# Attention scores as float32r high/low products: block-diagonal K ring, Q/K evacuation shared by ACT and DVE, carry copy removed

A Trainium2 kernel in raw Bass, reviewed for correctness before it was run.

## The reference

~~~python
import math
import jax, jax.numpy as jnp
from jax import lax
import numpy as np
D_MODEL = 1024
BATCH = 1
SEQ = 2048
DEPTH = 1
HEAD_DIM = 64
ATTN_GROUPS = ((128, 1), (512, 4), (2048, 16))
N_ATTN_GROUPS = len(ATTN_GROUPS)
HEADS_PER_GROUP = 8
N_ATTN_HEADS = N_ATTN_GROUPS * HEADS_PER_GROUP
ATTN_OUT_WIDTH = HEADS_PER_GROUP * HEAD_DIM
QKV_WIDTH = 3 * N_ATTN_HEADS * HEAD_DIM
BLOCK = 128
REL_BUCKETS = 32
REL_MAX_DIST = 2048
SSM_WIDTH = D_MODEL // 2
SSM_GROUP = 16
SSM_GROUPS = SSM_WIDTH // SSM_GROUP
SSM_STATE = 64
IN_WIDTH = QKV_WIDTH + SSM_WIDTH + 2 * D_MODEL
N_EXPERTS = 32
TOP_K = 4
D_FF = D_MODEL
SWIGLU_LIMIT = 7.0
SWIGLU_ALPHA = 1.702
EPS = 1e-6
kernel_name = "hybrid_dilated_attn_s5_moe_block"
def rms_norm(x, g):
    xf = x.astype(jnp.float32)
    y = xf * lax.rsqrt(jnp.mean(xf * xf, axis=-1, keepdims=True) + EPS) * g.astype(jnp.float32)
    return y.astype(x.dtype)
def head_rms_norm(t, g):
    tf = t.astype(jnp.float32)
    return tf * lax.rsqrt(jnp.mean(tf * tf, axis=-1, keepdims=True) + EPS) * g.astype(jnp.float32)[:, None, :]
def rel_bucket_np(dist):
    max_exact = REL_BUCKETS // 2
    d = np.maximum(dist, 1).astype(np.float32)
    large = max_exact + (np.log(d / max_exact) / math.log(REL_MAX_DIST / max_exact)
                         * (REL_BUCKETS - max_exact)).astype(np.int32)
    large = np.minimum(large, REL_BUCKETS - 1)
    return np.where(dist < max_exact, dist, large).astype(np.int32)
def dilated_window_attention(q, k, v, bias_table, window, dilation):
    b, s, h, dh = q.shape
    span = window // dilation
    L = s // dilation
    blk = min(BLOCK, L)
    nblk = -(-L // blk)
    Lp = nblk * blk
    def to_blocks(t):
        t = t.reshape(b, L, dilation, h, dh).transpose(0, 2, 1, 3, 4).reshape(b * dilation, L, h, dh)
        t = jnp.pad(t, ((0, 0), (0, Lp - L), (0, 0), (0, 0)))
        return t.reshape(b * dilation, nblk, blk, h, dh)
    def with_prev(t):
        prev = jnp.pad(t, ((0, 0), (1, 0), (0, 0), (0, 0), (0, 0)))[:, :-1]
        return jnp.concatenate([prev, t], axis=2)
    qb = to_blocks(q)
    kc = with_prev(to_blocks(k))
    vc = with_prev(to_blocks(v))
    qi = np.arange(blk)[:, None]
    ki = np.arange(2 * blk)[None, :]
    steps = qi + blk - ki
    band = (steps >= 0) & (steps <= span)
    key_pos = np.arange(nblk)[:, None] * blk - blk + np.arange(2 * blk)[None, :]
    mask = band[None] & (key_pos >= 0)[:, None, :]
    bucket = rel_bucket_np(np.clip(steps, 0, None) * dilation)
    bias = jnp.transpose(bias_table[bucket], (2, 0, 1)).astype(jnp.float32)
    logits = jnp.einsum('nbqhd,nbkhd->nbhqk', qb, kc) + bias
    logits = jnp.where(mask[None, :, None], logits, -jnp.inf)
    m = jnp.max(logits, axis=-1, keepdims=True)
    p = jnp.exp(logits - m)
    den = jnp.sum(p, axis=-1)
    o = jnp.einsum('nbhqk,nbkhd->nbqhd', p, vc) / jnp.transpose(den, (0, 1, 3, 2))[..., None]
    lse = jnp.transpose(m[..., 0] + jnp.log(den), (0, 1, 3, 2))
    o = o.reshape(b, dilation, Lp, h, dh)[:, :, :L].transpose(0, 2, 1, 3, 4).reshape(b, s, h, dh)
    lse = lse.reshape(b, dilation, Lp, h)[:, :, :L].transpose(0, 2, 1, 3).reshape(b, s, h)
    return o, lse
def s5_ssm(u, a_re, a_im, log_dt, b_re, b_im, c_re, c_im, d_skip):
    bsz, s, _ = u.shape
    uf = u.astype(jnp.float32).reshape(bsz, s, SSM_GROUPS, SSM_GROUP)
    lam = lax.complex(a_re.astype(jnp.float32), a_im.astype(jnp.float32))
    dt = jnp.exp(log_dt.astype(jnp.float32))[:, None]
    a_bar = jnp.exp(lam * dt)
    b_mat = lax.complex(b_re.astype(jnp.float32), b_im.astype(jnp.float32))
    b_bar = ((a_bar - 1.0) / lam)[..., None] * b_mat
    bu = jnp.einsum('bsgc,gnc->bsgn', uf.astype(jnp.complex64), b_bar)
    a_full = jnp.broadcast_to(a_bar, bu.shape)
    def combine(earlier, later):
        a1, b1 = earlier
        a2, b2 = later
        return a2 * a1, a2 * b1 + b2
    _, states = lax.associative_scan(combine, (a_full, bu), axis=1)
    c_mat = lax.complex(c_re.astype(jnp.float32), c_im.astype(jnp.float32))
    y = jnp.einsum('bsgn,gcn->bsgc', states, c_mat).real
    y = y + d_skip.astype(jnp.float32).reshape(SSM_GROUPS, SSM_GROUP) * uf
    return y.reshape(bsz, s, SSM_WIDTH).astype(u.dtype)
def moe_ffn(h, w_router, b_router, w_gu, b_gu, w_down, b_down):
    b, s, d = h.shape
    t = h.reshape(-1, d)
    logits = (t @ w_router + b_router).astype(jnp.float32)
    top_v, top_i = lax.top_k(logits, TOP_K)
    gates = jax.nn.softmax(top_v, axis=-1)
    flat_e = top_i.reshape(-1)
    order = jnp.argsort(flat_e)
    e_sorted = flat_e[order]
    tok = order // TOP_K
    xs = t[tok]
    sizes = jnp.bincount(flat_e, length=N_EXPERTS).astype(jnp.int32)
    gu = lax.ragged_dot(xs, w_gu, sizes) + b_gu[e_sorted]
    x_glu = jnp.minimum(gu[:, :D_FF], SWIGLU_LIMIT)
    x_lin = jnp.clip(gu[:, D_FF:], -SWIGLU_LIMIT, SWIGLU_LIMIT)
    act = x_glu * jax.nn.sigmoid(SWIGLU_ALPHA * x_glu) * (x_lin + 1.0)
    out = lax.ragged_dot(act, w_down, sizes) + b_down[e_sorted]
    out = out * gates.reshape(-1)[order][:, None].astype(out.dtype)
    y = jnp.zeros_like(t).at[tok].add(out)
    return y.reshape(b, s, d)
def setup_inputs(seed: int = 0) -> dict:
    key = jax.random.key(seed)
    ks = jax.random.split(key, 26)
    f32 = jnp.float32
    L = DEPTH
    nrm = lambda k, shape, scale: jax.random.normal(k, shape, f32) * scale
    n_idx = jnp.arange(SSM_STATE, dtype=f32)
    return {
        "x": nrm(ks[0], (BATCH, SEQ, D_MODEL), 1.0),
        "g_mix": 1.0 + nrm(ks[1], (L, D_MODEL), 0.02),
        "w_in": nrm(ks[2], (L, D_MODEL, IN_WIDTH), D_MODEL ** -0.5),
        "q_gain": 1.0 + nrm(ks[3], (L, N_ATTN_GROUPS, HEAD_DIM), 0.02),
        "k_gain": 1.0 + nrm(ks[4], (L, N_ATTN_GROUPS, HEAD_DIM), 0.02),
        "rel_bias": nrm(ks[5], (REL_BUCKETS, N_ATTN_HEADS), 0.5),
        "ssm_a_re": -0.5 + nrm(ks[6], (L, SSM_GROUPS, SSM_STATE), 0.01),
        "ssm_a_im": math.pi * n_idx + nrm(ks[7], (L, SSM_GROUPS, SSM_STATE), 0.01),
        "ssm_log_dt": jax.random.uniform(ks[8], (L, SSM_GROUPS), f32, math.log(1e-3), math.log(1e-1)),
        "ssm_b_re": nrm(ks[9], (L, SSM_GROUPS, SSM_STATE, SSM_GROUP), (2 * SSM_GROUP) ** -0.5),
        "ssm_b_im": nrm(ks[10], (L, SSM_GROUPS, SSM_STATE, SSM_GROUP), (2 * SSM_GROUP) ** -0.5),
        "ssm_c_re": nrm(ks[11], (L, SSM_GROUPS, SSM_GROUP, SSM_STATE), (2 * SSM_STATE) ** -0.5),
        "ssm_c_im": nrm(ks[12], (L, SSM_GROUPS, SSM_GROUP, SSM_STATE), (2 * SSM_STATE) ** -0.5),
        "ssm_d": nrm(ks[13], (L, SSM_WIDTH), 1.0),
        "w_glu": nrm(ks[14], (L, SSM_WIDTH, SSM_WIDTH), SSM_WIDTH ** -0.5),
        "b_glu": nrm(ks[15], (L, SSM_WIDTH), 0.01),
        "w_attn_proj": nrm(ks[16], (L, ATTN_OUT_WIDTH, D_MODEL), ATTN_OUT_WIDTH ** -0.5),
        "w_ssm_proj": nrm(ks[17], (L, SSM_WIDTH, D_MODEL), SSM_WIDTH ** -0.5),
        "w_out": nrm(ks[18], (L, D_MODEL, D_MODEL), D_MODEL ** -0.5),
        "g_ffn": 1.0 + nrm(ks[19], (L, D_MODEL), 0.02),
        "w_router": nrm(ks[20], (L, D_MODEL, N_EXPERTS), D_MODEL ** -0.5),
        "b_router": nrm(ks[21], (L, N_EXPERTS), 0.01),
        "w_gate_up": nrm(ks[22], (L, N_EXPERTS, D_MODEL, 2 * D_FF), D_MODEL ** -0.5),
        "b_gate_up": nrm(ks[23], (L, N_EXPERTS, 2 * D_FF), 0.01),
        "w_down": nrm(ks[24], (L, N_EXPERTS, D_FF, D_MODEL), D_FF ** -0.5),
        "b_down": nrm(ks[25], (L, N_EXPERTS, D_MODEL), 0.01),
    }
def reference(x, g_mix, w_in, q_gain, k_gain, rel_bias, ssm_a_re, ssm_a_im, ssm_log_dt,
              ssm_b_re, ssm_b_im, ssm_c_re, ssm_c_im, ssm_d, w_glu, b_glu, w_attn_proj,
              w_ssm_proj, w_out, g_ffn, w_router, b_router, w_gate_up, b_gate_up, w_down, b_down):
    b, s, _ = x.shape
    for l in range(DEPTH):
        h = rms_norm(x, g_mix[l])
        proj = h @ w_in[l]
        qkv = proj[..., :QKV_WIDTH].reshape(b, s, 3, N_ATTN_GROUPS, HEADS_PER_GROUP, HEAD_DIM)
        u = proj[..., QKV_WIDTH:QKV_WIDTH + SSM_WIDTH]
        gate_a = proj[..., QKV_WIDTH + SSM_WIDTH:QKV_WIDTH + SSM_WIDTH + D_MODEL]
        gate_b = proj[..., QKV_WIDTH + SSM_WIDTH + D_MODEL:]
        q = head_rms_norm(qkv[:, :, 0], q_gain[l]) * (HEAD_DIM ** -0.5)
        k = head_rms_norm(qkv[:, :, 1], k_gain[l])
        v = qkv[:, :, 2].astype(jnp.float32)
        outs, lses = [], []
        for gi, (window, dilation) in enumerate(ATTN_GROUPS):
            table = rel_bias[:, gi * HEADS_PER_GROUP:(gi + 1) * HEADS_PER_GROUP]
            o_g, lse_g = dilated_window_attention(q[:, :, gi], k[:, :, gi], v[:, :, gi], table, window, dilation)
            outs.append(o_g)
            lses.append(lse_g)
        w_den = jax.nn.softmax(jnp.stack(lses, axis=0), axis=0)
        attn = jnp.einsum('gbsh,gbshd->bshd', w_den, jnp.stack(outs, axis=0))
        y_a = attn.reshape(b, s, ATTN_OUT_WIDTH).astype(x.dtype) @ w_attn_proj[l]
        y_s = s5_ssm(u, ssm_a_re[l], ssm_a_im[l], ssm_log_dt[l], ssm_b_re[l], ssm_b_im[l],
                     ssm_c_re[l], ssm_c_im[l], ssm_d[l])
        y_s = jax.nn.gelu(y_s)
        y_s = y_s * jax.nn.sigmoid(y_s @ w_glu[l] + b_glu[l])
        y_b = y_s @ w_ssm_proj[l]
        mixed = jax.nn.sigmoid(gate_a) * y_a + jax.nn.sigmoid(gate_b) * y_b
        x = x + mixed @ w_out[l]
        h2 = rms_norm(x, g_ffn[l])
        x = x + moe_ffn(h2, w_router[l], b_router[l], w_gate_up[l], b_gate_up[l], w_down[l], b_down[l])
    return x
_drawn_inputs = setup_inputs
def setup_inputs(seed=0):
    import zlib
    import numpy as np
    out = dict(_drawn_inputs(seed))
    spreads = {}
    factors = {'g_mix': 2.929,
     'q_gain': 4.985,
     'k_gain': 5.45,
     'ssm_a_re': 200.0,
     'b_glu': 26.072,
     'b_gate_up': 8.0,
     'b_down': 22.792,
     'ssm_a_im': 21.805,
     'ssm_log_dt': 22.867,
     'ssm_b_re': 28.334,
     'ssm_b_im': 31.744,
     'ssm_c_re': 32.056,
     'ssm_c_im': 31.592,
     'b_router': 4.238}
    for name, (base, spread) in spreads.items():
        noise = np.random.default_rng([zlib.crc32(name.encode()), seed]).standard_normal(out[name].shape)
        drawn = base * np.exp(spread * noise) if base else spread * noise
        out[name] = __import__('jax').numpy.asarray(drawn.astype(out[name].dtype))
    for name, factor in factors.items():
        out[name] = (out[name] * factor).astype(out[name].dtype)
    return out
~~~

## The kernel before

This version passed the check below.

Parts that the change does not touch are left out, as marked.

~~~python
import math
from contextlib import ExitStack
import numpy as np
import concourse.bass as bass
from concourse import mybir
ALU = mybir.AluOpType
ACT = mybir.ActivationFunctionType
AX = mybir.AxisListType
F32 = mybir.dt.float32
F32R = mybir.dt.float32r
I32 = mybir.dt.int32
U32 = mybir.dt.uint32
ds = bass.ds
P = 128
D = 1024
KD = D // P
S = 2048
NT = S // P
DH = 64
GROUPS = ((128, 1), (512, 4), (2048, 16))
HG = 8
AW = HG * DH
NFT = AW // P
QKV = 3 * len(GROUPS) * AW
EPS = 1e-6
CH = 512
NCH = S // CH
NBLK = CH // P
MASKED = 1e30
BUCKETS, MAX_DIST = 32, 2048
STEPS_W = 384
RW = DH + 2
SW = 512
SG, SC, SN = 32, 16, 64
PAIRS = SG // 2
TS = 16
NC = S // TS
NE = 32
TOPK = 4
FF = 1024
NF = FF // P
SIZES = (384, 336, 320, 304, 288, 272, 256, 240, 224, 208, 192, 176, 160)
LARGE, HALF = SIZES[0], 256
NK = len(SIZES)
NGT = LARGE // P
REGION = -(-S // LARGE) * LARGE
SLOTS = NE * REGION + LARGE
DUMP = S + LARGE
TW = 3 + NK
TILES = 2 * NE + 2
LIMIT, ALPHA = 7.0, 1.702
GATE_LIMIT = LIMIT / (1.0 + math.exp(-ALPHA * LIMIT))
class Tools:
# ... lines 54 to 57 left out
    def sb(self, name, shape, dt=F32):
        return self.ctx.enter_context(self.nc.sbuf_tensor(f"{self.tag}_{name}", list(shape), dt))
    def ps(self, name, shape=(P, 512), dt=F32):
        return self.ctx.enter_context(self.nc.psum_tensor(f"{self.tag}_{name}", list(shape), dt))
    def sem(self, name):
        self.taken.append(self.nc.alloc_semaphore(f"{self.tag}_{name}"))
        return self.taken[-1]
    def give_back(self):
        for sem in self.cleared:
            self.nc.release_semaphore(sem)
        Tools.used = Tools.used + self.taken
    def clear_used(self, pool):
# ... lines 70 to 76 left out
        self.cleared, Tools.used = Tools.used, []
    def sems(self, names):
        return [self.sem(n) for n in names.split()]
class Steps:
# ... lines 81 to 107 left out
def project(nc, x, g_row, w_in, ident, ssm, rel_bias, onehot, prm, rho, s5_d, rows_d, rep_d, u_d, qkv_d, gate_d,
            pads, fills, sums_d, comb_d, early, rows0):
    XR, RAW, RING, OR, KH = 3, 5, 6, 4, KD // 2
    NJ, NQ = CH // P, 7
    CONST, CONST_AT = 10, (3, 6, 9, 12)
    BIAS = 9
    HALVINGS = 10
    TWO_PI = 2 * np.pi
# ... lines 116 to 118 left out
    ROUND = 1.5 * 2.0 ** 23
    BP = 4
    NG = len(GROUPS)
    W, OM, KT = TS * SC, (TS + 1) * SC, TS * SC // P
    a_re, a_im, log_dt, b_re, b_im, c_re, c_im, d_skip = ssm
    tab_d, cpad_d, inT_d, first_d = s5_d
    COPY, Q, GATE = "copy", "q", "gate"
# ... lines 126 to 147 left out
    NX = len(prods)
    NSTEP = NX * NJ
    NS = NX * KH
# ... lines 151 to 172 left out
    FIRST = NJ * len(plain)
    BASE = FIRST + 5 * NJ * len(seven)
    SECOND = BASE + NJ * len(seven)
# ... lines 176 to 187 left out
]
        needs[uses[0]] = i + 1
    SUMMED = ((S1, A21, A22, ALU.add), (S2, S1, A11, ALU.subtract), (S3, A11, A21, ALU.subtract), (S4, A12, S2, ALU.subtract))
# ... lines 191 to 198 left out
    LOAD_AT = {1: 3, 2: 4, 3: 5, 5: 6, 10: 7}
    NORM_AT = {1: 2, 2: 3, 6: 4, 7: 5, 9: 6, 13: 7}
    TILE_AT = {1: 2, 2: 3, 9: 4, 11: 5, 13: 6, 15: 7}
    PAIR_AT = (42, 53, 64, 75)
    LATER = KH * (NQ - 1)
    SUM_AT = [4 + 7 * k for k in range(LATER)] + [226 + 7 * k for k in range(KH)]
    SUMS = [(q, kk) for q in (1, 2, 3, 4, 5, 6, 0) for kk in range(KH)]
    stored = [16 * 7 * n for n in range(NJ + 1)]
    LOAD_MAPS, ZERO, MAPS, TABLES = 90, 88, 94, 200
    PADS_AT = range(ZERO + 6, TABLES, 7)
    def at(m, t):
        return round((m * NT + t) * NSTEP / (14 * NT))
    REP_AT = [at(BIAS + 1, 4) + 5 * n for n in range(16)]
    last_u = max(e for e, v in enumerate(outs) if v[1] == COPY and v[2][1] is None)
    U_AT = outs[last_u][0] + 12
    with ExitStack() as ctx:
# ... lines 215 to 297 left out
        with nc.Block(no_gpsimd_drain=True) as block:
# ... lines 299 to 364 left out
            def _(sp):
# ... lines 366 to 456 left out
                def store_rows():
                    sp.wait_ge(rows_saved, NG)
                    for g in range(NG):
                        sp.dma_start(rows_d[g * HG:(g + 1) * HG, :], rows[g]).then_inc(rows_out, 16)
                load_x(0)
                load_slice(0)
# ... lines 463 to 619 left out
            def _(act):
# ... lines 621 to 630 left out
                def root(n):
                    act.wait_ge(ms_ready, n + 1)
                    act.activation(rms[:, n % 2:n % 2 + 1], ms[:, n % 2:n % 2 + 1], ACT.Sqrt).then_inc(rms_ready, 1)
                def high(i):
                    half, o, j = blocks_[i]
                    act.wait_ge(turned, i + 1)
                    if buffer_free[i]:
                        act.wait_ge(mm, buffer_free[i])
                    act.activation(ah[o][:, :, j * P:(j + 1) * P], pt[i % 2][:, :].rearrange("p (k n) -> p k n", k=KH),
                                   ACT.Copy).then_inc(high_ready, 1)
                def split(s):
                    act.wait_ge(raw_in[s % RAW], 16 * (s // RAW) + 16)
                    if s >= RING:
# ... lines 644 to 646 left out
                        else:
                            act.wait_ge(w_free, x * (KH - 1) + kk + 1)
                    act.activation(wh[:, s % RING, :], raw[s % RAW], ACT.Copy).then_inc(wh_ready, 1)
                def sum_high(n):
                    o, kks = SUMMED[n // 2][0], slice(n % 2 * 2, n % 2 * 2 + 2)
                    act.wait_ge(blk_sum, n + 1)
                    act.activation(ah[o][:, kks, :], place(xt[n % 2], 0, KH // 2, CH), ACT.Copy).then_inc(blk_high, 1)
                def leave(g):
                    if g not in act_post:
                        return
                    act.wait_ge(mm, g + 1)
                    if g in out_of:
# ... lines 659 to 661 left out
                        act.activation(ot[e % OR][:, :], bank(g)[:, :],
                                       ACT.Sigmoid if outs[e][1] == GATE else ACT.Copy).then_inc(act_done, 1)
                    else:
                        if before_u[g]:
                            act.wait_ge(dve_done, before_u[g])
                        act.activation(u_of(g)[:, :], bank(g)[:, :], ACT.Copy).then_inc(act_done, 1)
                def gate_out(g):
                    if g in out_of and out_of[g] in g_no:
# ... lines 670 to 705 left out
                def head_roots(g):
                    if g in out_of and out_of[g] in q_no:
# ... lines 708 to 711 left out
                        act.activation(hrms[:, i % 2, :], hss[:, i % 2, :], ACT.Sqrt, bias=eps[:, :],
                                       scale=1.0 / DH).then_inc(hrms_ready, 1)
                square(0)
                root(0)
# ... lines 716 to 726 left out
                for g in range(NSTEP + 4):
# ... lines 728 to 756 left out
                    if g == MAPS + 6:
                        act.wait_ge(decay_known, 1)
                        act.activation(rho[:, :], lre, ACT.Exp, scale=float(TS)).then_inc(rho_ready, 1)
            @block.vector
            def _(dve):
# ... lines 762 to 771 left out
                def normalise(b):
# ... lines 773 to 779 left out
                    stt(t[:, :], t[:, :], rstd[:, z], gb[:, :], ALU.mult, ALU.mult).then_inc(h_ready, 1)
                def low(i):
                    half, o, j = blocks_[i]
                    part = (slice(None), slice(None), slice(j * P, (j + 1) * P))
# ... lines 784 to 969 left out
                def bias_rows():
                    for g in range(NG):
                        dve.wait_ge(rows_mm, g + 1)
                        dve.tensor_copy(rows[g], pt[g % 2][0:HG, 0:STEPS_W]).then_inc(rows_saved, 1)
                def blocks(p):
                    for h in range(2):
                        rows, cols = slice(SN * h, SN * (h + 1)), slice(SC * h, SC * (h + 1))
                        dve.tensor_copy(bblk[p % 2][rows, 0, cols], br[rows, p, :]).then_inc(blocks_ready, 1)
                        tsc(bblk[p % 2][rows, 1, cols], bi[rows, p, :], -1.0, None, ALU.mult).then_inc(blocks_ready, 1)
                def save_pair(p):
                    go_on = Steps(dve, step_f, 2 * p)
# ... lines 981 to 1052 left out
def s5(nc, u_d, ident, rho, s5_d, y_out, loads, early, rows0):
    tab_d, cpad_d, inT_d, first_d = s5_d
    BP = 4
    NB = PAIRS // BP
    W = TS * SC
    KT = W // P
    JT = TS // KT
    with ExitStack() as ctx:
# ... lines 1061 to 1089 left out
        with nc.Block(no_gpsimd_drain=True) as block:
            @block.sync
            def _(sp):
# ... lines 1093 to 1122 left out
                def store(b):
                    sp.wait_ge(o_saved, 4 * (b + 1))
                    sp.dma_start(y_out[:, b, :], yT[b % 2][:, :]).then_inc(y_stored[b % 2], 16)
                load_maps(0)
# ... lines 1127 to 1144 left out
                for z in range(2):
                    sp.wait_ge(y_stored[z], 16 * NB // 2)
            @block.gpsimd
            def _(pool):
# ... lines 1149 to 1165 left out
            def _(pe):
# ... lines 1167 to 1227 left out
                def turn_outputs(b):
                    pe.wait_ge(y_saved, BP * b + BP)
                    for n in range(4):
                        i = 4 * b + n
                        if i >= 2:
                            pe.wait_ge(o_saved, i - 1)
                        for j in range(4):
                            last = pe.transpose(ps_o[i % 2][:, j, :], tok[:, 4 * n + j, b * P:(b + 1) * P], ident[:, :])
# ... lines 1236 to 1246 left out
            def _(act):
                def save_inputs(p):
# ... lines 1249 to 1252 left out
                    act.activation(u8[b % 2][:, q, :, :, :].rearrange("p h k n -> p (h k) n"), ps_t[:, :, :],
                                   ACT.Copy).then_inc(u8_ready, 1)
                def save_states(b, n):
                    act.wait_ge(x_mm, BP * b + 2 * n + 2)
                    if b:
                        act.wait_ge(rotated, 4 * b)
                    act.activation(xs[:, 2 * n:2 * n + 2, :, :], ps_x[n][:, :, :, :], ACT.Copy).then_inc(x_saved, 1)
                def forward(b):
                    for q in range(BP):
# ... lines 1262 to 1278 left out
            def _(dve):
# ... lines 1280 to 1316 left out
                def save_yT(b):
                    if b >= 2:
                        dve.wait_ge(y_stored[b % 2], 16 * (b // 2))
                    for n in range(4):
                        i = 4 * b + n
                        dve.wait_ge(o_turned, i + 1)
                        dve.tensor_copy(yT[b % 2][:, :].rearrange("p (n j) -> p j n", j=TS)[:, 4 * n:4 * n + 4, :],
                                        ps_o[i % 2][:, :, :]).then_inc(o_saved, 1)
                for b in range(2):
                    scan(b)
                for b in range(NB):
                    if b + 2 < NB:
                        scan(b + 2)
                    save_yT(b)
def bucket_onehot():
    hot = np.zeros((BUCKETS + 1, len(GROUPS), STEPS_W), np.float32)
    exact = BUCKETS // 2
    for g, (window, dilation) in enumerate(GROUPS):
        steps = 2 * P - 1 - np.arange(STEPS_W)
        inside = (steps >= 0) & (steps <= window // dilation)
        dist = np.clip(steps, 0, None) * dilation
        far = exact + (np.log(np.maximum(dist, 1).astype(np.float32) / exact) / np.log(MAX_DIST / exact)
                       * (BUCKETS - exact)).astype(np.int32)
        bucket = np.where(dist < exact, dist, np.minimum(far, BUCKETS - 1))
        hot[bucket[inside], g, np.nonzero(inside)[0]] = 1.0
        hot[BUCKETS, g] = np.where(inside, 0.0, MASKED)
    return hot
def shifted_bias(rep_d, g):
    return bass.AP(rep_d.tensor, rep_d.offset + g * HG * STEPS_W + P - 1,
                   [[len(GROUPS) * HG * STEPS_W - 1, P], [STEPS_W, HG], [1, 2 * P]])
def attention(nc, qkv_d, gains, rep_d, ident, pieces, spare, early, rows0, y_src, att_d):
    NB, PR = 6, 3
    AO = 4
    blocks = [(0, b * P, 1, b == 0) for b in range(NT)]
    blocks += [(1, b * 4 * P + r, 4, b == 0) for r in range(4) for b in range(NT // 4)]
    blocks += [(2, r, 16, True) for r in range(16)]
    NBL = len(blocks)
    PB = HG // 2
    NU = NBL * PB
    with ExitStack() as ctx:
        t_ = Tools(nc, ctx, "att")
        bias = [early[:, :].rearrange("p (h s) -> p h s", h=HG)]
        bias += [t_.sb(f"bias{g}", [P, HG, 2 * P]) for g in range(1, len(GROUPS))]
        blk = [rows0[:, :].rearrange("p (i n) -> p i n", i=3)]
        blk += [spare[:, r * 3 * AW:(r + 1) * 3 * AW].rearrange("p (i n) -> p i n", i=3) for r in range(NB - 1)]
        qz = [t_.sb(f"qz{z}", [P, HG, P]) for z in range(2)]
        kT = [t_.sb(f"kT{z}", [P, NFT, 2 * P]) for z in range(2)]
        sc = [t_.sb(f"sc{z}", [P, 2, 2 * P]) for z in range(3)]
        pp = [t_.sb(f"pp{z}", [P, 2, 2 * P]) for z in range(3)]
        ppT = [t_.sb(f"ppT{z}", [P, 2, 2 * P]) for z in range(3)]
        ao = [t_.sb(f"ao{z}", [P, HG, RW]) for z in range(AO)]
        raw = [t_.sb(f"raw{r}", [P, 2 * AW]) for r in range(PR)]
        sb = [t_.ps(f"s{z}", (P, 2, 2 * P)) for z in range(3)]
        tb = [t_.ps(f"t{z}", (P, 2, 2 * P)) for z in range(2)]
        ob = [t_.ps(f"o{z}") for z in range(2)]
        qk = t_.ps("qk", (P, NFT, P))
        blk_in = [t_.sem(f"blk_in{r}") for r in range(NB)]
        ao_out = [t_.sem(f"ao_out{z}") for z in range(AO)]
        raw_in = [t_.sem(f"raw_in{r}") for r in range(PR)]
        bias_in = [t_.sem(f"bias_in{g}") for g in range(len(GROUPS))]
        (y0_in, gain_ready, high, low, zeros, q_turned, q_ready, k_turned, k_ready, k_kept, s_mm, s_read, p_ready, t_mm, pt_ready, pv_mm,
         o_saved) = t_.sems("y0_in gain_ready high low zeros q_turned q_ready k_turned k_ready k_kept s_mm s_read p_ready t_mm "
                            "pt_ready pv_mm o_saved")
        def first(n):
            return P if blocks[n][3] else 0
        def goes_on(n):
            return n < NBL and not blocks[n][3]
        kept = [sum(goes_on(m + 1) for m in range(n)) for n in range(NBL + 1)]
        with nc.Block(no_gpsimd_drain=True) as block:
            @block.sync
            def _(sp):
                def load(n):
                    g, row, step, _ = blocks[n]
                    if n >= NB:
                        sp.wait_ge(pv_mm, PB * (n - NB + 2))
                    sp.dma_start(blk[n % NB][:, :, :], qkv_d[g, row:row + (P - 1) * step + 1:step, :, :]).then_inc(
                        blk_in[n % NB], 16)
                def load_bias(g):
                    sp.dma_start(bias[g][:, :, :], shifted_bias(rep_d, g)).then_inc(bias_in[g], 16)
                for n in range(1, NB - 1):
                    load(n)
                for g in range(1, len(GROUPS)):
                    load_bias(g)
                for n in range(NBL):
                    if n + NB - 1 < NBL:
                        load(n + NB - 1)
                    if n % 2 == 0 and n // 2 < len(pieces):
                        r = n // 2
                        if r >= PR:
                            sp.wait_ge(low, r - PR + 1)
                        sp.dma_start(raw[r % PR][:, :], pieces[r][0]).then_inc(raw_in[r % PR], 16)
                    if n == NT + 1:
                        sp.wait_ge(s_read, 2 * PB * NT)
                        sp.dma_start(early[:, :].rearrange("p (k n) -> p k n", n=CH), y_src).then_inc(y0_in, 16)
                    g, row, step, _ = blocks[n]
                    sp.wait_ge(o_saved, n + 1)
                    sp.dma_start(att_d[g, row:row + (P - 1) * step + 1:step, :],
                                 ao[n % AO][:, :, :].rearrange("p h w -> p (h w)")).then_inc(ao_out[n % AO], 16)
                sp.wait_ge(y0_in, 16)
                for z in range(AO):
                    sp.wait_ge(ao_out[z], 16 * len(range(z, NBL, AO)))
            @block.gpsimd
            def _(pool):
                for z in range(2):
                    pool.memset(qz[z][:, :, :], 0.0).then_inc(zeros, 1)
                t_.clear_used(pool)
                for n in range(NBL):
                    if goes_on(n + 1):
                        pool.wait_ge(k_ready, n + 1)
                        if n:
                            pool.wait_ge(s_mm, PB * n)
                        pool.tensor_copy(kT[(n + 1) % 2][:, :, 0:P], kT[n % 2][:, :, P:2 * P]).then_inc(k_kept, 1)
                    if n % 2 and n // 2 < len(pieces):
                        r = n // 2
                        _, h, l = pieces[r]
                        pool.wait_ge(raw_in[r % PR], 16 * (r // PR) + 16)
                        pool.tensor_copy(h, raw[r % PR][:, :]).then_inc(high, 1)
                        pool.wait_ge(high, r + 1)
                        pool.tensor_tensor(l, raw[r % PR][:, :], h.bitcast(F32), ALU.subtract).then_inc(low, 1)
            @block.tensor
            def _(pe):
                def turn_q(n):
                    if n:
                        pe.wait_ge(blk_in[n % NB], 16 * (n // NB) + (16 if n % NB else 0))
                        pe.wait_ge(k_ready, n)
                    for f in range(NFT):
                        last = pe.transpose(qk[:, f, :], blk[n % NB][:, 0, f * P:(f + 1) * P], ident[:, :])
                    last.then_inc(q_turned, 1)
                def turn_k(n):
                    pe.wait_ge(q_ready, 2 * n + 2)
                    for f in range(NFT):
                        last = pe.transpose(qk[:, f, :], blk[n % NB][:, 1, f * P:(f + 1) * P], ident[:, :])
                    last.then_inc(k_turned, 1)
                def scores(u):
                    n, j = divmod(u, PB)
                    off = first(n)
                    if j == 0:
                        pe.wait_ge(k_ready, n + 1)
                        if not off:
                            pe.wait_ge(k_kept, kept[n])
                    if u >= 3:
                        pe.wait_ge(s_read, 2 * (u - 3) + 2)
                    for e in range(2):
                        last = pe.matmul(sb[u % 3][:, e, off:], qz[n % 2][:, 2 * j + e, :], kT[n % 2][:, j, off:],
                                         start=True, stop=True)
                    last.then_inc(s_mm, 1)
                def turn_p(u):
                    n = u // PB
                    pe.wait_ge(p_ready, 2 * u + 2)
                    if u >= 2:
                        pe.wait_ge(pt_ready, u - 1)
                    for e in range(2):
                        for k in range(first(n) // P, 2):
                            last = pe.transpose(tb[u % 2][:, e, k * P:(k + 1) * P], pp[u % 3][:, e, k * P:(k + 1) * P],
                                                ident[:, :])
                    last.then_inc(t_mm, 1)
                def values(u):
                    n, j = divmod(u, PB)
                    k0 = first(n) // P
                    pe.wait_ge(pt_ready, u + 1)
                    if j == 0 and n >= 2:
                        pe.wait_ge(o_saved, n - 1)
                    for e in range(2):
                        cols = slice((2 * j + e) * DH, (2 * j + e + 1) * DH)
                        for k in range(k0, 2):
                            last = pe.matmul(ob[n % 2][:, cols], ppT[u % 3][:, e, k * P:(k + 1) * P],
                                             blk[(n - 1 + k) % NB][:, 2, cols], start=(k == k0), stop=(k == 1))
                    last.then_inc(pv_mm, 1)
                turn_q(0)
                turn_k(0)
                for step in range(NU + 3):
                    n, j = divmod(step, PB)
                    if step < NU:
                        scores(step)
                    if n + 1 < NBL:
                        if j == 0:
                            turn_q(n + 1)
                        elif j == 2:
                            turn_k(n + 1)
                    if 0 <= step - 2 < NU:
                        turn_p(step - 2)
                    if 0 <= step - 3:
                        values(step - 3)
            @block.scalar
            def _(act):
                act.wait_ge(zeros, 2)
                def save_q(n):
                    act.wait_ge(q_turned, n + 1)
                    for e in range(2):
                        rows = slice(DH * e, DH * e + DH)
                        act.activation(qz[n % 2][rows, e:HG:2, :], qk[rows, :, :], ACT.Copy).then_inc(q_ready, 1)
                def probabilities(u):
                    n, j = divmod(u, PB)
                    off = first(n)
                    for e in range(2):
                        h = 2 * j + e
                        act.wait_ge(s_read, 2 * u + e + 1)
                        if e == 0 and u >= 3:
                            act.wait_ge(t_mm, u - 2)
                        act.activation(pp[u % 3][:, e, off:], sc[u % 3][:, e, off:], ACT.Exp, bias=ao[n % AO][:, h, DH:DH + 1],
                                       scale=-1.0, accum_out=ao[n % AO][:, h, DH + 1:DH + 2]).then_inc(p_ready, 1)
                def save_o(n):
                    act.wait_ge(pv_mm, PB * (n + 1))
                    act.activation(ao[n % AO][:, :, 0:DH], ob[n % 2][:, :].rearrange("p (h d) -> p h d", h=HG),
                                   ACT.Copy).then_inc(o_saved, 1)
                save_q(0)
                for u in range(NU):
                    n, j = divmod(u, PB)
                    probabilities(u)
                    if j == 0 and n + 1 < NBL:
                        save_q(n + 1)
                    if j == 3 and n:
                        save_o(n - 1)
                save_o(NBL - 1)
            @block.vector
            def _(dve):
                dve.scalar_tensor_tensor(gains[1][:, :], gains[0][:, :], -(DH ** -0.5), gains[1][:, :], ALU.mult,
                                         ALU.mult).then_inc(gain_ready, 1)
                dve.wait_ge(gain_ready, 1)
                def save_k(n):
                    g = blocks[n][0]
                    dve.wait_ge(k_turned, n + 1)
                    dve.tensor_scalar(kT[n % 2][:, :, P:2 * P], qk[:, :, :], gains[1][:, g:g + 1], None,
                                      ALU.mult).then_inc(k_ready, 1)
                def add_bias(u):
                    n, j = divmod(u, PB)
                    off = first(n)
                    if j == 0 and n and blocks[n][0] != blocks[n - 1][0]:
                        dve.wait_ge(bias_in[blocks[n][0]], 16)
                    if j == 0 and n >= AO:
                        dve.wait_ge(ao_out[n % AO], 16 * (n // AO))
                    dve.wait_ge(s_mm, u + 1)
                    if u >= 3:
                        dve.wait_ge(p_ready, 2 * (u - 3) + 2)
                    for e in range(2):
                        h = 2 * j + e
                        dve.tensor_tensor_reduce(sc[u % 3][:, e, off:], sb[u % 3][:, e, off:],
                                                 bias[blocks[n][0]][:, h, off:], 1.0, MASKED, ALU.add, ALU.min,
                                                 ao[n % AO][:, h, DH:DH + 1]).then_inc(s_read, 1)
                def save_p(u):
                    off = first(u // PB)
                    dve.wait_ge(t_mm, u + 1)
                    if u >= 3:
                        dve.wait_ge(pv_mm, u - 2)
                    dve.tensor_copy(ppT[u % 3][:, :, off:], tb[u % 2][:, :, off:]).then_inc(pt_ready, 1)
                save_k(0)
                for step in range(NU + 2):
                    n, j = divmod(step, PB)
                    if step < NU:
                        add_bias(step)
                    if j == 2 and n + 1 < NBL:
                        save_k(n + 1)
                    if step >= 2:
                        save_p(step - 2)
def mix(nc, ident, yT_d, att_d, gate_d, weights, b_glu, w_out, spare, early, rows0, x_rows, mixed_d):
    KA = AW // P
    NO = D // P
    NG = len(GROUPS)
    COMBINE_AT, TURN_AT, SPLIT_AT = ((2, 3, 4, 5), (0, 1, 3, 4)), ((3, 4, 5, 6), (1, 3, 4, 5)), (1, 0)
    GLU_AT = {2: (0, 1), 4: (2, 3)}
    GATED_AT, LOAD_AT = (3, 5), ((2, 3, 4, 5), (1, 2, 4, 5))
    GR, MR, OB = 3, 3, 4
    with ExitStack() as ctx:
        t_ = Tools(nc, ctx, "mix")
        ring = [t_.sb(f"ring{r}", [P, 2, CH]) for r in range(GR)]
        gh, gl, wsh, wsl, wah, wal = weights
        a_at, c_at, m_at = KA * CH, KA * CH + 2 * NG * HG * RW, KA * CH + 2 * NG * HG * RW + 2 * AW
        y = early[:, :].rearrange("p (k n) -> p k n", k=KA)
        yh, yl, ah, al = ([t_.sb(f"{n}{z}", [P, KA, CH], F32R) for z in range(2)] for n in ("yh", "yl", "ah", "al"))
        sg = [spare[:, z * CH:(z + 1) * CH] for z in range(2)]
        mx = [rows0[:, r * CH:(r + 1) * CH] for r in range(MR)]
        tb = [t_.sb(f"tb{z}", [P, CH]) for z in range(2)]
        bg = t_.sb("bg", [P, KA])
        a = [[spare[:, a_at + n * HG * RW:a_at + (n + 1) * HG * RW].rearrange("p (h w) -> p h w", h=HG)
              for n in range(z * NG, (z + 1) * NG)] for z in range(2)]
        low, den, rden = ([spare[:, at + z * HG:at + (z + 1) * HG] for z in range(2)]
                          for at in (2 * CH + 2 * HG * n for n in range(3)))
        dif, wgt, part = ([spare[:, at + z * NG * HG:at + (z + 1) * NG * HG].rearrange("p (g h) -> p g h", g=NG)
                           for z in range(2)] for at in (2 * CH + 6 * HG + 2 * NG * HG * n for n in range(3)))
        comb, (m1, m2) = ([spare[:, at + n * AW:at + (n + 1) * AW] for n in range(2)] for at in (c_at, m_at))
        pg = [t_.ps(f"g{z}") for z in range(2)]
        pt = [t_.ps(f"t{z}", (P, NFT, P)) for z in range(2)]
        po = [t_.ps(f"o{z}") for z in range(OB)]
        ring_in = [t_.sem(f"ring_in{r}") for r in range(GR)]
        a_in = [t_.sem(f"a_in{z}") for z in range(2)]
        mx_out = [t_.sem(f"mx_out{r}") for r in range(MR)]
        (bg_in, y_in, yh_ready, yl_ready, glu_mm, sig, gated, y2h_ready, y2l_ready, step, added,
         dif_ready, w_ready, combined, turned, ah_ready, al_ready, mm, weighed_a, weighed_b, mx_ready, wo_in) = t_.sems(
            "bg_in y_in yh_ready yl_ready glu_mm sig gated y2h_ready y2l_ready step added "
            "dif_ready w_ready combined turned ah_ready al_ready mm weighed_a weighed_b mx_ready wo_in")
        with nc.Block(no_gpsimd_drain=True) as block:
# ... lines 1608 to 1719 left out
            def _(act):
                def split_y(c):
# ... lines 1722 to 1725 left out
                    for k in range(KA):
                        act.activation(yh[c % 2][:, k, :], y[:, k, :], ACT.Copy).then_inc(yh_ready, 1)
                def sigmoid(c, f):
                    act.wait_ge(glu_mm, KA * c + f + 1)
# ... lines 1730 to 1732 left out
                def split_gated(c):
                    act.wait_ge(glu_mm, KA * c + KA)
                    for k in range(KA):
                        act.wait_ge(gated, KA * c + k + 1)
                        act.activation(yh[c % 2][:, k, :], y[:, k, :], ACT.Copy).then_inc(y2h_ready, 1)
                def weigh(n):
                    act.wait_ge(dif_ready, n + 1)
# ... lines 1740 to 1742 left out
                def save(n):
                    act.wait_ge(turned, n + 1)
                    act.activation(ah[n // NBLK % 2][:, :, n % NBLK * P:(n % NBLK + 1) * P], pt[n % 2][:, :, :],
                                   ACT.Copy).then_inc(ah_ready, 1)
                split_y(0)
                weigh(0)
# ... lines 1749 to 1900 left out
def route(nc, x, mixed_d, w, early, g_row, w_router, b_router, ident, upper, ones, acc_d, h2_d, slots_d,
          table_d):
    with ExitStack() as ctx:
# ... lines 1904 to 1944 left out
        with nc.Block(no_gpsimd_drain=True) as block:
            @block.sync
            def _(sp):
                def load(t, z):
                    sp.dma_start(mt[z][:, :].rearrange("p (k n) -> p k n", k=KD),
                                 mixed_d[:, :, ds(t * P, P)]).then_inc(x_in[z], 16)
                    sp.dma_start(xt[z][:, :], rows(x, t)).then_inc(x_in[z], 16)
                sp.dma_start(gb[:, :], on_rows(g_row, P)).then_inc(c_in, 16)
                load(1, 1)
# ... lines 1954 to 1961 left out
            def _(act):
# ... lines 1963 to 1966 left out
                def normalise(t, z):
                    act.wait_ge(ms_ready, t + 1)
                    act.activation(rms[:, :], ms[:, :], ACT.Sqrt).then_inc(rms_ready, 1)
                    act.dma_start(rows(acc_d, t), x1[z][:, :]).then_inc(x1_out[z], 16)
                    act.wait_ge(h2_ready, t + 3)
                    act.dma_start(rows(h2_d, t), h2[z][:, :]).then_inc(h2_out[z], 16)
                def save(t):
                    for h in range(2):
# ... lines 1975 to 1977 left out
                        act.activation(h2T[:, 4 * h:4 * h + 4, :], pt[h][:, :].rearrange("p (k n) -> p k n", k=4),
                                       ACT.Copy).then_inc(h2T_ready, 1)
                def gates(t):
                    act.wait_ge(ex_in, t + 2)
                    act.activation(ex[:, :], v8[:, 0:TOPK], ACT.Exp, bias=nbest[:, :],
                                   accum_out=esum[:, :]).then_inc(ex_ready, 1)
                def split(t, i, z, first=False):
                    if not first:
                        act.wait_ge(mm, 2 * t - 2)
                    if z or not first:
                        act.wait_ge(x_in[z], 32 * i + 32 * z)
                    act.activation(mh[z][:, :], mt[z][:, :], ACT.Copy).then_inc(mh_ready, 1)
                def tile(i, z, more):
                    t = 2 * i + z
# ... lines 1992 to 1996 left out
                for k in range(KD):
                    act.activation(wh[:, k, :], w[:, k, :], ACT.Copy).then_inc(wh_ready, 1)
                    if k in (0, KD - 1):
                        split(k // (KD - 1), 0, k // (KD - 1), True)
# ... lines 2001 to 2100 left out
            def _(dve):
# ... lines 2102 to 2106 left out
                FRONT, PER = 2, 13
# ... lines 2108 to 2230 left out
def experts(nc, ident, w_gu, b_gu, w_down, b_down, h2_d, acc_d, slots_d, table_d):
    RAW = 4
    G3 = LARGE // P
    B6 = 2 * G3
    with ExitStack() as ctx:
# ... lines 2236 to 2289 left out
        with nc.Block() as block:
# ... lines 2291 to 2337 left out
            def _(pool):
# ... lines 2339 to 2364 left out
                def tile(i, size):
# ... lines 2366 to 2375 left out
                    stop_until(pool, cur_ready, i + 2, tick)
                    pool.tensor_copy(own[:, :], lim[:, 0:1]).then_inc(own_ready, 1)
                    stop_until(pool, own_ready, i + 1, tick)
                    pool.tensor_scalar(chosen[:, :], lane[:, :], own[:, :], None, ALU.is_equal).then_inc(chosen_ready, 1)
                    stop_until(pool, chosen_ready, i + 1, tick)
                    fetch(i + 1, ng)
# ... lines 2382 to 2499 left out
            def _(act):
                act.wait_ge(rows_in, 32)
                act.activation(biases_[0:2 * NE, :], bd[0:2 * NE, :], ACT.Copy).then_inc(rows_high, 1)
                ends = numbers(act)
                def split_gate_up(i, f, free=None):
                    if free is not None:
                        act.wait_ge(gu_mm, free)
                    act.wait_ge(wg_in[f % RAW], 16 * (NF // RAW) * i + 16 * (f // RAW) + 16)
                    act.activation(flat(wgh[f % 2][:, :, :, :]), flat(wg[f % RAW][:, :, :, :]), ACT.Copy).then_inc(
                        wgh_ready, 1)
                def split_down(i, f, free=None):
                    if free is not None:
                        act.wait_ge(down_mm, free)
                    act.wait_ge(wd_in[f % RAW], 16 * (NF // RAW) * i + 16 * (f // RAW) + 16)
                    act.activation(wdh[f % 2][:, :], wd[f % RAW][:, :], ACT.Copy).then_inc(wdh_ready, 1)
                def save_x(i, nb, size=LARGE):
                    for b in range(nb):
                        g, h = divmod(b, 2)
                        act.wait_ge(turned, B6 * i + b + 1)
                        act.activation(xh[:, 4 * h:4 * h + 4, g * P:(g + 1) * P],
                                       turn_bank(b, size)[:, :].rearrange("p (k n) -> p k n", k=4),
                                       ACT.Copy).then_inc(xh_ready, counts_for(b, nb))
                def scale(done, g, ng):
                    act.wait_ge(cur_ready, done + 1)
                    act.wait_ge(y_ready, done * B6 + (2 * g + 2 if g < ng - 1 else B6))
                    act.activation(y[:, g, :], y[:, g, :], ACT.Copy, scale=cur[:, g, 1:2].bitcast(F32)).then_inc(
                        y_scaled, 1 if g < ng - 1 else 1 + G3 - ng)
                def weigh(i, size):
# ... lines 2528 to 2689 left out
def hybrid_layer(nc, a, acc_d):
    Tools.used = []
    scratch = lambda name, shape, dt=F32: nc.dram_tensor(name, list(shape), dt, kind="Internal").ap()
# ... lines 2693 to 2707 left out
    with ExitStack() as outer:
# ... lines 2709 to 2711 left out
        with ExitStack() as over:
# ... lines 2713 to 2728 left out
            with ExitStack() as ctx:
                KA = AW // P
# ... lines 2731 to 2752 left out
def kernel(x, g_mix, w_in, q_gain, k_gain, rel_bias, ssm_a_re, ssm_a_im, ssm_log_dt, ssm_b_re, ssm_b_im, ssm_c_re,
# ... lines 2754 to 2780 left out
    a = {k: nc.dram_tensor(f"in_{k}", v.shape, mybir.dt.from_np(v.dtype), kind="ExternalInput").ap()
         for k, v in arrays.items()}
    out = nc.dram_tensor("out", [DUMP, D], F32, kind="ExternalOutput").ap()
# ... lines 2784 to 2787 left out
~~~

## The change

The score matmuls of the attention stage move from plain fp32 to three float32r products (qh·kh, qh·kl, ql·kh). The zero padding that separates the two heads of a partition pair moves from Q to K, so one 256-column matmul serves both heads. K is held in a ring of three blocks, so the previous block's K is read in place and the GPSIMD carry copy goes away. ScalarE writes the high parts and VectorE the residuals. A shallower weight staging ring and the unused tail of `spare` pay for the extra SBUF.

~~~diff
--- before.py
+++ after.py
@@ -1344,9 +1344,9 @@
 def shifted_bias(rep_d, g):
     return bass.AP(rep_d.tensor, rep_d.offset + g * HG * STEPS_W + P - 1,
                    [[len(GROUPS) * HG * STEPS_W - 1, P], [STEPS_W, HG], [1, 2 * P]])
 def attention(nc, qkv_d, gains, rep_d, ident, pieces, spare, early, rows0, y_src, att_d):
-    NB, PR = 6, 3
+    NB, PR, KR = 6, 1, 3
     AO = 4
     blocks = [(0, b * P, 1, b == 0) for b in range(NT)]
     blocks += [(1, b * 4 * P + r, 4, b == 0) for r in range(4) for b in range(NT // 4)]
     blocks += [(2, r, 16, True) for r in range(16)]
@@ -1358,11 +1358,13 @@
         bias = [early[:, :].rearrange("p (h s) -> p h s", h=HG)]
         bias += [t_.sb(f"bias{g}", [P, HG, 2 * P]) for g in range(1, len(GROUPS))]
         blk = [rows0[:, :].rearrange("p (i n) -> p i n", i=3)]
         blk += [spare[:, r * 3 * AW:(r + 1) * 3 * AW].rearrange("p (i n) -> p i n", i=3) for r in range(NB - 1)]
-        qz = [t_.sb(f"qz{z}", [P, HG, P]) for z in range(2)]
-        kT = [t_.sb(f"kT{z}", [P, NFT, 2 * P]) for z in range(2)]
-        sc = [t_.sb(f"sc{z}", [P, 2, 2 * P]) for z in range(3)]
+        qT = [t_.sb(f"qT{z}", [P, HG, P], F32R) for z in range(2)]
+        qh, ql = ([t[:, i * NFT:(i + 1) * NFT, :] for t in qT] for i in range(2))
+        kh, kl = ([t_.sb(f"{n}{r}", [P, NFT, 2, P], F32R) for r in range(KR)] for n in ("kh", "kl"))
+        sc = [t_.sb(f"sc{z}", [P, 2, 2 * P]) for z in range(2)]
+        sc += [spare[:, (NB - 1) * 3 * AW:].rearrange("p (e n) -> p e n", e=2)]
         pp = [t_.sb(f"pp{z}", [P, 2, 2 * P]) for z in range(3)]
         ppT = [t_.sb(f"ppT{z}", [P, 2, 2 * P]) for z in range(3)]
         ao = [t_.sb(f"ao{z}", [P, HG, RW]) for z in range(AO)]
         raw = [t_.sb(f"raw{r}", [P, 2 * AW]) for r in range(PR)]
@@ -1373,16 +1375,13 @@
         blk_in = [t_.sem(f"blk_in{r}") for r in range(NB)]
         ao_out = [t_.sem(f"ao_out{z}") for z in range(AO)]
         raw_in = [t_.sem(f"raw_in{r}") for r in range(PR)]
         bias_in = [t_.sem(f"bias_in{g}") for g in range(len(GROUPS))]
-        (y0_in, gain_ready, high, low, zeros, q_turned, q_ready, k_turned, k_ready, k_kept, s_mm, s_read, p_ready, t_mm, pt_ready, pv_mm,
-         o_saved) = t_.sems("y0_in gain_ready high low zeros q_turned q_ready k_turned k_ready k_kept s_mm s_read p_ready t_mm "
+        (y0_in, gain_ready, high, low, zeros, q_turned, q_high, q_ready, k_turned, k_high, k_ready, s_mm, s_read, p_ready, t_mm, pt_ready, pv_mm,
+         o_saved) = t_.sems("y0_in gain_ready high low zeros q_turned q_high q_ready k_turned k_high k_ready s_mm s_read p_ready t_mm "
                             "pt_ready pv_mm o_saved")
         def first(n):
             return P if blocks[n][3] else 0
-        def goes_on(n):
-            return n < NBL and not blocks[n][3]
-        kept = [sum(goes_on(m + 1) for m in range(n)) for n in range(NBL + 1)]
         with nc.Block(no_gpsimd_drain=True) as block:
             @block.sync
             def _(sp):
                 def load(n):
@@ -1416,17 +1415,13 @@
                 for z in range(AO):
                     sp.wait_ge(ao_out[z], 16 * len(range(z, NBL, AO)))
             @block.gpsimd
             def _(pool):
-                for z in range(2):
-                    pool.memset(qz[z][:, :, :], 0.0).then_inc(zeros, 1)
+                for r in range(KR):
+                    for t in (kh[r], kl[r]):
+                        pool.memset(t[:, :, :, :].bitcast(F32), 0.0).then_inc(zeros, 1)
                 t_.clear_used(pool)
                 for n in range(NBL):
-                    if goes_on(n + 1):
-                        pool.wait_ge(k_ready, n + 1)
-                        if n:
-                            pool.wait_ge(s_mm, PB * n)
-                        pool.tensor_copy(kT[(n + 1) % 2][:, :, 0:P], kT[n % 2][:, :, P:2 * P]).then_inc(k_kept, 1)
                     if n % 2 and n // 2 < len(pieces):
                         r = n // 2
                         _, h, l = pieces[r]
                         pool.wait_ge(raw_in[r % PR], 16 * (r // PR) + 16)
@@ -1437,9 +1432,9 @@
             def _(pe):
                 def turn_q(n):
                     if n:
                         pe.wait_ge(blk_in[n % NB], 16 * (n // NB) + (16 if n % NB else 0))
-                        pe.wait_ge(k_ready, n)
+                        pe.wait_ge(k_ready, 2 * n)
                     for f in range(NFT):
                         last = pe.transpose(qk[:, f, :], blk[n % NB][:, 0, f * P:(f + 1) * P], ident[:, :])
                     last.then_inc(q_turned, 1)
                 def turn_k(n):
@@ -1450,16 +1445,16 @@
                 def scores(u):
                     n, j = divmod(u, PB)
                     off = first(n)
                     if j == 0:
-                        pe.wait_ge(k_ready, n + 1)
-                        if not off:
-                            pe.wait_ge(k_kept, kept[n])
+                        pe.wait_ge(k_ready, 2 * n + 2)
                     if u >= 3:
                         pe.wait_ge(s_read, 2 * (u - 3) + 2)
-                    for e in range(2):
-                        last = pe.matmul(sb[u % 3][:, e, off:], qz[n % 2][:, 2 * j + e, :], kT[n % 2][:, j, off:],
-                                         start=True, stop=True)
+                    for k in range(off // P, 2):
+                        own = (n - 1 + k) % KR
+                        for q, t in ((qh, kh), (qh, kl), (ql, kh)):
+                            last = pe.matmul(sb[u % 3][:, :, k * P:(k + 1) * P], q[n % 2][:, j, :], t[own][:, j, :, :],
+                                             start=(q is qh and t is kh), stop=(q is ql))
                     last.then_inc(s_mm, 1)
                 def turn_p(u):
                     n = u // PB
                     pe.wait_ge(p_ready, 2 * u + 2)
@@ -1498,14 +1493,21 @@
                     if 0 <= step - 3:
                         values(step - 3)
             @block.scalar
             def _(act):
-                act.wait_ge(zeros, 2)
+                act.wait_ge(gain_ready, 1)
                 def save_q(n):
                     act.wait_ge(q_turned, n + 1)
+                    act.activation(qh[n % 2], qk[:, :, :], ACT.Copy).then_inc(q_high, 1)
+                def save_k(n):
+                    g = blocks[n][0]
+                    act.wait_ge(k_turned, n + 1)
+                    if n < KR:
+                        act.wait_ge(zeros, 2 * n + 2)
                     for e in range(2):
                         rows = slice(DH * e, DH * e + DH)
-                        act.activation(qz[n % 2][rows, e:HG:2, :], qk[rows, :, :], ACT.Copy).then_inc(q_ready, 1)
+                        act.activation(kh[n % KR][rows, :, e, :], qk[rows, :, :], ACT.Copy,
+                                       scale=gains[1][rows, g:g + 1]).then_inc(k_high, 1)
                 def probabilities(u):
                     n, j = divmod(u, PB)
                     off = first(n)
                     for e in range(2):
@@ -1519,26 +1521,35 @@
                     act.wait_ge(pv_mm, PB * (n + 1))
                     act.activation(ao[n % AO][:, :, 0:DH], ob[n % 2][:, :].rearrange("p (h d) -> p h d", h=HG),
                                    ACT.Copy).then_inc(o_saved, 1)
                 save_q(0)
+                save_k(0)
                 for u in range(NU):
                     n, j = divmod(u, PB)
-                    probabilities(u)
                     if j == 0 and n + 1 < NBL:
                         save_q(n + 1)
+                    if j == 2 and n + 1 < NBL:
+                        save_k(n + 1)
+                    probabilities(u)
                     if j == 3 and n:
                         save_o(n - 1)
                 save_o(NBL - 1)
             @block.vector
             def _(dve):
                 dve.scalar_tensor_tensor(gains[1][:, :], gains[0][:, :], -(DH ** -0.5), gains[1][:, :], ALU.mult,
                                          ALU.mult).then_inc(gain_ready, 1)
                 dve.wait_ge(gain_ready, 1)
-                def save_k(n):
+                def low_q(n):
+                    dve.wait_ge(q_high, n + 1)
+                    dve.tensor_tensor(ql[n % 2], qk[:, :, :], qh[n % 2].bitcast(F32), ALU.subtract).then_inc(q_ready, 2)
+                def low_k(n):
                     g = blocks[n][0]
-                    dve.wait_ge(k_turned, n + 1)
-                    dve.tensor_scalar(kT[n % 2][:, :, P:2 * P], qk[:, :, :], gains[1][:, g:g + 1], None,
-                                      ALU.mult).then_inc(k_ready, 1)
+                    for e in range(2):
+                        rows = slice(DH * e, DH * e + DH)
+                        dve.wait_ge(k_high, 2 * n + e + 1)
+                        dve.scalar_tensor_tensor(kl[n % KR][rows, :, e, :], qk[rows, :, :], gains[1][rows, g:g + 1],
+                                                 kh[n % KR][rows, :, e, :].bitcast(F32), ALU.mult,
+                                                 ALU.subtract).then_inc(k_ready, 1)
                 def add_bias(u):
                     n, j = divmod(u, PB)
                     off = first(n)
                     if j == 0 and n and blocks[n][0] != blocks[n - 1][0]:
@@ -1558,17 +1569,20 @@
                     dve.wait_ge(t_mm, u + 1)
                     if u >= 3:
                         dve.wait_ge(pv_mm, u - 2)
                     dve.tensor_copy(ppT[u % 3][:, :, off:], tb[u % 2][:, :, off:]).then_inc(pt_ready, 1)
-                save_k(0)
+                low_q(0)
+                low_k(0)
                 for step in range(NU + 2):
                     n, j = divmod(step, PB)
                     if step < NU:
                         add_bias(step)
-                    if j == 2 and n + 1 < NBL:
-                        save_k(n + 1)
                     if step >= 2:
                         save_p(step - 2)
+                    if j == 0 and n + 1 < NBL:
+                        low_q(n + 1)
+                    if j == 2 and n + 1 < NBL:
+                        low_k(n + 1)
 def mix(nc, ident, yT_d, att_d, gate_d, weights, b_glu, w_out, spare, early, rows0, x_rows, mixed_d):
     KA = AW // P
     NO = D // P
     NG = len(GROUPS)
~~~

## The check

The check is the build for the chip, then a run in the instruction-level simulator with its race detector on. The run must end, and the outputs must be finite and agree with the reference within bounds. The ways it can end:

A. it passes
B. a data race: two accesses to the same memory (SBUF, PSUM or DRAM) that nothing orders, a PSUM bank conflict among them
C. a semaphore race: a wait that different increments can meet, or an increment or clear that is not ordered with a wait and can change what the wait sees
D. deadlock or hang: instructions wait on each other for ever, whether the build finds the cycle, the simulator stops, or the run times out
E. NaN or inf turns up in an output or on the way
F. wrong values: finite, but they differ from the reference by more than the check allows
G. a read of memory that was never written or still holds another tile's data, or an access out of bounds
H. the build refuses the kernel: no space, an operand or instruction that the hardware rules do not allow, or a check of the builder such as low-precision accumulation
I. the chip stops the program with an error

## The review, before the run

**PSUM bank `qk` (least trusted).** PE writes it; ACT and DVE read it.
- For Q, `low_q` waits `q_high >= n+1`, so DVE reads after ACT. `turn_k` waits `q_ready >= 2n+2`, met by the single `then_inc(q_ready, 2)`. The next `turn_q(n)` waits `k_ready >= 2n`, which is both halves of `low_k(n-1)`.
- For K, DVE waits only `k_high >= 2n+e+1`. It can therefore read rows 0–63 while ACT still reads rows 64–127 of the same bank.
- These are different quadrants. The Trainium skill (PSUM — Partial Sum Buffer) says such accesses run clean. A checker keyed on bank alone would object.

**K ring.** `kh/kl[n%3]` was last read by the scores of block n-2, as previous keys.
- `turn_k(n)` is issued at step 4(n-1)+2, after all of those scores. ACT waits `k_turned >= n+1` before writing, and DVE follows through `k_high`.
- The old code relied on the same in-order PE argument for `qz`.
- `qh/ql[n%2]` were last read by block n-2, before `turn_q(n)` at step 4(n-1). Safe.

**Zero blocks.** The six memsets run in order kh0, kl0, kh1, kl1, kh2, kl2. `zeros >= 2n+2` for n = 0, 1, 2 covers both tiles of each slot. Later writes touch only the diagonal, so the zeros persist and no unwritten byte reaches PE.

**Deadlock.**
- ACT now does `save_q(n+1)` and `save_k(n+1)` before `probabilities(u)`. They wait on transposes at PE steps 4n and 4n+2, which need only earlier `blk_in`, `s_read`, `k_ready`, `q_ready`, `p_ready`, `pt_ready` and `o_saved`.
- In DVE step 4n+2, `save_p(4n)` waits for `turn_p(4n)`. That follows `turn_k(n+1)`, which needs `low_q(n+1)` from DVE step 4n. No cycle appears.
- `values(4m)` waits for `save_o(m-2)`, issued at ACT u = 4m-1. Fine. The last blocks are guarded by `n + 1 < NBL`.

**Raw ring with PR = 1.** Load r waits `low >= r`; the pool waits `raw_in >= 16(r+1)`. One DMA is in flight at a time, and the pool no longer waits on PE directly. Safe inside the loop.

**Pool tail.** The last piece's `low` increment is awaited by nobody. Formerly a later `k_kept` copy, awaited by PE, ordered it. Now the last write of `l` reaches `mix` only through the end of `nc.Block(no_gpsimd_drain=True)`. If that barrier does not wait for the pool's last instruction, this is a race on `l` or on clearing `low`. This is the second doubtful place.

**Accumulation.** sb is one bank. Each k half runs start, middle, stop in sequence; the second start clears bits only after the first group has stopped. `q is qh and t is kh` compares list identities correctly. DVE reads after `s_mm`.

**Layout.** `kh[rows_e, j, e, :]` is K of head 2j+e, so the [128,2,128] output matches the old columns. `(n-1+k) % KR` picks previous, then own. First blocks run only k = 1.

**Space.**
- Private SBUF goes from about 70 to about 76 KiB per partition: +16 for kh/kl over kT, −8 for raw, −2 for sc. `mix` takes about 80 beside the same shared weights, so this should fit.
- `sc[2]` needs `spare` 8192 wide. That agrees with `w` in `route`, which looks like the same 8×1024 buffer. It starts at 7680, where the last `blk` ends.

**Operands.** ACT Copy with a pointer scale is already used in `experts`. `scalar_tensor_tensor` has one PSUM input, and its two SBUF operands start on the same partition. Memset through `.bitcast(F32)` on a float32r tile is the only build question: a rule that every producer be float32r would refuse it.

**Numerics.** kl = k·gain − kh and ql = q − qh. Only the low·low term is dropped. ACT waits `gain_ready` before using the scale.

Chances: A 0.62, B 0.16, C 0.04, D 0.03, E 0.01, F 0.03, G 0.02, H 0.08, I 0.01.
Forecast: A.

## The result

The version failed with a semaphore race.

~~~text
SemaphoreRace: Pool (I-24315) clears semaphore 230:att_low from 10 to 0 but is not ordered after these increments of it, which may then land after it:
  Pool (I-15431) (incremented it to 10)
~~~

## The repair

A later version passed the same check. Against the failing version:

~~~diff
--- before.py
+++ after.py
@@ -1422,18 +1422,19 @@
                 t_.clear_used(pool)
                 for n in range(NBL):
                     if n % 2 and n // 2 < len(pieces):
                         r = n // 2
                         _, h, l = pieces[r]
                         pool.wait_ge(raw_in[r % PR], 16 * (r // PR) + 16)
                         pool.tensor_copy(h, raw[r % PR][:, :]).then_inc(high, 1)
                         pool.wait_ge(high, r + 1)
                         pool.tensor_tensor(l, raw[r % PR][:, :], h.bitcast(F32), ALU.subtract).then_inc(low, 1)
+                pool.wait_ge(low, len(pieces))
             @block.tensor
             def _(pe):
                 def turn_q(n):
                     if n:
                         pe.wait_ge(blk_in[n % NB], 16 * (n // NB) + (16 if n % NB else 0))
                         pe.wait_ge(k_ready, 2 * n)
                     for f in range(NFT):
                         last = pe.transpose(qk[:, f, :], blk[n % NB][:, 0, f * P:(f + 1) * P], ident[:, :])
                     last.then_inc(q_turned, 1)
~~~

## Why

**The fault.** The tenth increment of `low` has no wait anywhere. Pool makes one increment per piece, with `pool.tensor_tensor(l, raw[r % PR][:, :], h.bitcast(F32), ALU.subtract).then_inc(low, 1)`. The message shows ten of them, so the pieces are r = 0 to 9, and r = 9 falls in trip n = 19 of Pool's loop.

The only waits on `low` are SP's `sp.wait_ge(low, r - PR + 1)`, under `if r >= PR`. With `PR` = 1 the last one is at r = 9 and asks for 9. Increments 1 to 9 are therefore awaited and the tenth is not, which matches the single increment that the message lists.

**Why the earlier version passed.** With `PR` = 3 SP's last wait asked only for 7, so increments 8, 9 and 10 had no direct wait either. They were covered by later work on the same engine. In trips after n = 19 Pool still ran `pool.tensor_copy(kT[(n + 1) % 2][:, :, 0:P], kT[n % 2][:, :, P:2 * P]).then_inc(k_kept, 1)`. `goes_on` holds for blocks 21–23, 25–27 and 29–31, so nine such copies followed the last piece. PE waited for each through `pe.wait_ge(k_kept, kept[n])`, and `kept[31]` takes in the copy of trip 30.

The change deletes the copy and that wait. Trips 20 to 47 of Pool's loop are now empty, and the r = 9 subtract is Pool's last instruction in the loop.

**How the message arises.** Pool runs from there to the end of a block built with `nc.Block(no_gpsimd_drain=True)`, and later clears `att_low`. The clear and the increment are on one engine, but the checker does not take program order as proof that the increment has landed. It saw 10 when it cleared, so in that run the increment had landed; the report says that the increment "may then land after it".

The other Pool semaphores are closed. `high` is awaited up to 10 by `pool.wait_ge(high, r + 1)`. `zeros` is awaited up to 6 by ScalarE at n = 2.

**The repair.** It is one line after the loop, `pool.wait_ge(low, len(pieces))`. Pool stays there until `low` is 10. The clear comes later in Pool's own stream, so it is now ordered after every increment.

This is a cure: the wait passes only when the last subtract has completed, so its write of `l` has been made too. The float32r products, the K ring, the split of the evacuation between ScalarE and VectorE, and `PR` = 1 are untouched by the repair, and that version passed. None of them is the fault; the removal of the `k_kept` chain, with no wait put in its place, is.

**Not settled.**
- That the checker let the `k_kept` chain cover the earlier `low` increments is inferred from the pass of the earlier version; its rule is not shown.
- The stage that makes the clear, and the body of `clear_used`, are left out.
- Only the first report is shown, so it is open whether the last write of `l` was also unordered against its reader in `mix`.
- Keeping `PR` = 3 without the copies would by the same count leave increments 8 to 10 without a direct wait; the wait for `high` at r = 9 might still cover 8 and 9 by the same inferred rule (not run).

## On a chip

It could do harm in principle: the Trainium skill (PSUM — Partial Sum Buffer) says that the sequencer waits only for dispatch of earlier engine instructions, so a later clear may run while the subtract is still in flight. A late increment would leave the semaphore at 1 for its next user, whose wait could pass one count early. This is improbable if Pool meets the other engines at the end of the block, since 28 blocks of attention follow the trip of the last piece; no chip run is shown.

## The review in hindsight

The review named the cause but chose another letter. Under "Pool tail" it says "The last piece's `low` increment is awaited by nobody" and "Formerly a later `k_kept` copy, awaited by PE, ordered it", which is the fault.

It then stopped at "If that barrier does not wait for the pool's last instruction, this is a race on `l` or on clearing `low`" and forecast A, with C at 0.04. The condition was left open although the flag that the review itself quotes, `no_gpsimd_drain=True`, speaks to it. The count was also at hand. SP's waits end at `r - PR + 1` = `len(pieces)` - 1 against `len(pieces)` increments.

`give_back` and `clear_used` show that semaphores are cleared and released for later stages, so an increment awaited by nobody points to C before B. The least trust went to the `qk` bank instead, and the repaired version passed with those lines unchanged. The doubt over the memset through `.bitcast(F32)` closed the same way.

## What to carry to other kernels

When a change deletes an instruction and its semaphore, list what the wait on it ordered besides its own data: earlier increments on the same engine may have depended on it. For every semaphore that is cleared later, compare the total of increments with the largest value that a wait ordered before the clear asks for; a last increment without a wait may race with the clear, even on the same engine. Where a block leaves an engine undrained and no other engine waits for its last count, end that engine's stream with a wait for its own last count or an explicit drain.
